# A change to a kernel

A Trainium2 kernel in raw Bass. Each change is traced through the code before it is run; then its result is given, and at the end why.

## The inputs

From the reference program:

~~~python
D_MODEL = 1024
BATCH = 1
SEQ = 512
DEPTH = 2
CTX_LEN = 256
GRID_W = 64
D_MIX = D_MODEL
ML_HEADS = 4
ML_DV = D_MIX // (2 * ML_HEADS)
ML_DK = ML_DV // 2
ML_CHUNK = 64
CONV_W = 5
NA_HEADS = 8
NA_DH = (D_MIX - ML_HEADS * ML_DV) // NA_HEADS
NA_WIN_H = 8
NA_WIN_W = 16
NA_QB = 16
NA_BAND_W = 2 * NA_WIN_W
ROPE_BASE = 10000.0
PEER_HEADS = 8
PEER_NKEYS = 128
PEER_EXPERTS = PEER_NKEYS * PEER_NKEYS
PEER_TOPK = 16
PEER_DKEY = 256
PEER_TB = 128
N_MOD = 6
ML_QK_W = 2 * ML_HEADS * ML_DK
ML_V_W = ML_HEADS * ML_DV
ML_G_W = 4 * ML_HEADS
NA_W = NA_HEADS * NA_DH
D_IN = ML_QK_W + 2 * ML_V_W + ML_G_W + 3 * NA_W
DEEPNORM_ALPHA = (2.0 * DEPTH) ** 0.25
DEEPNORM_BETA = (8.0 * DEPTH) ** -0.25
LN_EPS = 1e-5
kernel_name = 'hybrid_mlstm_natten_peer_dit'
_drawn_inputs = setup_inputs
def setup_inputs(seed: int = 0) -> dict:
    key = jax.random.key(seed)
    ks = jax.random.split(key, 20)
    f32 = jnp.float32
    def nrm(k, shape, scale):
        return scale * jax.random.normal(k, shape, f32)
    L = DEPTH
    gate_base = jnp.repeat(jnp.array([0.0, 3.0, 0.0, 3.0], f32), ML_HEADS)
    return {
        'x': nrm(ks[0], (BATCH, SEQ, D_MODEL), 1.0),
        'c': nrm(ks[1], (BATCH, D_MODEL), 1.0),
        'ctx': nrm(ks[2], (BATCH, CTX_LEN, D_MODEL), 1.0),
        'c_ctx': nrm(ks[3], (D_MODEL,), 1.0),
        'ada_w': nrm(ks[4], (L, D_MODEL, N_MOD * D_MODEL), D_MODEL ** -0.5),
        'ada_b': nrm(ks[5], (L, N_MOD * D_MODEL), 0.02),
        'w_in': nrm(ks[6], (L, D_MODEL, D_IN), D_MODEL ** -0.5),
        'b_gate': gate_base + nrm(ks[7], (L, ML_G_W), 0.1),
        'conv_w': nrm(ks[8], (L, CONV_W, ML_QK_W), CONV_W ** -0.5),
        'ml_norm_w': 1.0 + nrm(ks[9], (L, ML_V_W), 0.1),
        'na_rpb': nrm(ks[10], (L, NA_HEADS, 2 * NA_WIN_H - 1, 2 * NA_WIN_W - 1), 0.1),
        'w_out': nrm(ks[11], (L, D_MIX, D_MODEL), DEEPNORM_BETA * D_MIX ** -0.5),
        'ln1_w': 1.0 + nrm(ks[12], (L, D_MODEL), 0.1),
        'ln1_b': nrm(ks[13], (L, D_MODEL), 0.02),
        'peer_wq': nrm(ks[14], (L, D_MODEL, PEER_HEADS * PEER_DKEY), D_MODEL ** -0.5),
        'peer_keys': nrm(ks[15], (L, PEER_HEADS, 2, PEER_NKEYS, PEER_DKEY // 2), (PEER_DKEY // 2) ** -0.5),
        'peer_up': nrm(ks[16], (L, PEER_EXPERTS, D_MODEL), D_MODEL ** -0.5),
        'peer_down': nrm(ks[17], (L, PEER_EXPERTS, D_MODEL), DEEPNORM_BETA),
        'ln2_w': 1.0 + nrm(ks[18], (L, D_MODEL), 0.1),
        'ln2_b': nrm(ks[19], (L, D_MODEL), 0.02),
    }
def setup_inputs(seed=0):
    import zlib
    import numpy as np
    out = dict(_drawn_inputs(seed))
    spreads = {}
    factors = {'na_rpb': 4.967}
    for name, (base, spread) in spreads.items():
        noise = np.random.default_rng([zlib.crc32(name.encode()), seed]).standard_normal(out[name].shape)
        drawn = base * np.exp(spread * noise) if base else spread * noise
        out[name] = jnp.asarray(drawn.astype(out[name].dtype))
    for name, factor in factors.items():
        out[name] = (out[name] * factor).astype(out[name].dtype)
    return out
~~~

## The kernel

This version passes the check below. Parts that the changes do not touch are left out, as marked.

~~~python
from contextlib import ExitStack
import numpy as np
import concourse.bass as bass
# ... lines 4 to 9 stand in the diff
P = 128
D = 1024
KD = D // P
L = 2
CTX, SEQ = 256, 512
NT, NCT = (CTX + SEQ) // P, CTX // P
T = CTX + SEQ
GRID_W = 64
ROWS = SEQ // GRID_W
MLH, DV, DK = 4, 128, 64
NAH, DH = 8, 64
QB, BAND, WIN = 16, 32, 16
NBAND = GRID_W // QB
BAND_LO = [min(max(b * QB - WIN // 2, 0), GRID_W - BAND) for b in range(NBAND)]
LOC = ROWS * BAND
N_MOD = 6
SH1, SC1, G1, SH2, SC2, G2 = range(N_MOD)
D_IN = 3088
COL_ML, COL_V, COL_O, COL_G, COL_NQ, COL_NK, COL_NV = 0, 512, 1024, 1536, 1552, 2064, 2576
PH, NKEY, TOPK = 8, 128, 16
NEXP = NKEY * NKEY
ALPHA = (2.0 * L) ** 0.25
EPS = 1e-5
# ... lines 33 to 39 stand in the diff
    c[:, C_ID:C_ID + P] = np.eye(P)
    for m in range(P):
# ... lines 42 to 48 left out
    for b in range(NBAND):
# ... lines 50 to 53 left out
        c[:, C_MASK + b * LOC:C_MASK + (b + 1) * LOC] = np.tile(np.where(ok, 0.0, MASKED), (1, ROWS))
# ... lines 55 to 61 left out
    def __init__(self, eng, sem, token=None):
        self.eng, self.sem, self.token, self.n = eng, sem, token, 0
    def link(self, ins):
        self.n += 1
        ins.then_inc(self.sem, 1)
        self.eng.wait_ge(self.sem, self.n)
        return ins
    def restart(self):
        self.eng.sem_inc(self.token, 1)
        self.eng.sem_clear(self.sem)
        self.n = 0
def proj_jobs(l):
    q_ctx = l < L - 1
# ... lines 75 to 110 left out
def b_sources(j):
    return list(range(j, NCT)) if j < NCT else [0, 1] + list(range(j, NT))
def b_len(i, t0):
# ... lines 114 to 124 stand in the diff
    return max(n for n, j in enumerate(jobs) if j[0] == kind) + 1
# ... lines 126 to 128 left out
def ordinals(jobs):
    count, out = {"v": 0, "a": 0}, []
    for j in jobs:
# ... lines 132 to 148 stand in the diff
        iota = CN[:, C_IOTA:C_IOTA + TOPK]
        class Region:
            def __init__(self, at=0):
                self.at = at
            def __call__(self, *shape):
                n = int(np.prod(shape))
                v = arena[:, self.at:self.at + n]
                self.at += n
                assert self.at <= ARENA_W, self.at
                if len(shape) == 2:
                    return v.rearrange("p (a b) -> p a b", a=shape[0])
                if len(shape) == 3:
                    return v.rearrange("p (a b c) -> p a b c", a=shape[0], b=shape[1])
                return v
# ... lines 163 to 182 left out
        wtok_at = r.at
        wtok = r(2, KD, 512)
# ... lines 185 to 190 stand in the diff
        assert r.at <= sigo_at + NT * 512
        r = Region(vml_at)
        cvs = r(2, 776)
        rt = r(2, 512)
# ... lines 195 to 201 left out
        H = r(NT, 512)
# ... lines 203 to 210 left out
        WD = r(2, N_BLK)
        biasb = r(2, 4, LOC)
        prob = r(2, 512)
        probT = r(2, 512)
# ... lines 215 to 220 stand in the diff
        ln1r = r(2, D)
        tmp = r(2, D)
        lns = r(2, 2, 6)
# ... lines 224 to 254 stand in the diff
        gsum = r(PH)
        dots = r(TOPK)
        acts = r(TOPK)
# ... lines 258 to 263 stand in the diff
            if name not in sems:
                sems[name] = ctx.enter_context(nc.semaphore(name))
            return sems[name]
        barrier = sem("stage_barrier")
        bar_n = {}
        def meet(e, who):
            bar_n[who] = bar_n.get(who, 0) + 1
            e.drain()
            e.sem_inc(barrier, 1)
            e.wait_ge(barrier, 5 * bar_n[who])
            e.sem_inc(sem("stage_passed"), 1)
        def reset(e, who, scope, ch=None):
            if who == "dve":
                for name, x in sems.items():
                    if name.startswith(scope):
                        ins = e.sem_clear(x)
                ch.link(ins)
            meet(e, who)
# ... lines 282 to 285 left out
        def _(e):
            e.dma_start(sT[:], cT).then_inc(sem("c_loaded"), 16)
            e.dma_start(adab[0:2, :], ada_b.rearrange("(o l) n -> o (l n)", o=1).to_broadcast([2, L * N_MOD * D])).then_inc(sem("adab_loaded"), 16)
            for n in range(24):
                if n >= 3:
# ... lines 291 to 297 stand in the diff
                e.dma_start(mod_d[l], mod_v[0:2, l, :]).then_inc(sem("mod_stored"), 16)
            e.wait_ge(sem("mod_stored"), 16 * L)
            e.wait_ge(sem("x_loaded"), 16)
            e.wait_ge(sem("const_loaded"), 16)
            meet(e, "sp")
            for l in range(L):
                jobs = proj_jobs(l)
# ... lines 305 to 310 stand in the diff
                    col = (COL_V, COL_O, COL_NV)[n]
# ... lines 312 to 322 left out
                e.wait_ge(sem("L.proj_mm"), last_job(jobs, "X"))
# ... lines 324 to 327 left out
                e.dma_start(nwrow, ml_norm_w[l:l + 1, :].to_broadcast([P, 512])).then_inc(sem("L.nw_loaded"), 16)
                for h in range(MLH):
                    if h >= 2:
# ... lines 331 to 336 stand in the diff
                    e.dma_start(biasb[:, n % 2], bias[l, n // 2][:, 4 * (n % 2):4 * (n % 2) + 4, :]).then_inc(sem(f"L.bias_loaded{n % 2}"), 16)
                meet(e, "sp")
                e.dma_start(wo[:], w_out[l].rearrange("(k p) n -> p k n", p=P)).then_inc(sem("L.wo_loaded"), 16)
                for cnd in range(2):
# ... lines 341 to 358 stand in the diff
        @block.tensor
        def _(e):
            e.wait_ge(sem("silu_c"), 1)
            for n in range(24):
                e.wait_ge(sem(f"adaw_loaded{n % 3}"), 16 * (n // 3 + 1))
                if n >= 4:
                    e.wait_ge(sem("mod_row"), n - 3)
                for k in range(KD):
                    mm = e.matmul(ps[n % 4][0:2, :], sT[:, k, :], adaw[:, n % 3, k, :], start=(k == 0), stop=(k == KD - 1))
                mm.then_inc(sem("mod_mm"), 1)
            e.wait_ge(sem("mod_row"), 24)
            e.wait_ge(sem("const_loaded"), 16)
            for l in range(L):
                for c in range(N_MOD * KD):
                    mm = e.transpose(ps[4 + l][:, 2 * c:2 * c + 2], mod_v[0:2, l, c * P:(c + 1) * P], ident[0:2, 0:2])
                mm.then_inc(sem("modcol_t"), 1)
            e.wait_ge(sem("x_loaded"), 16)
            meet(e, "pe")
            for l in range(L):
# ... lines 378 to 505 left out
                for t in range(t0, NT):
# ... lines 507 to 509 left out
                    for hf in range(2):
                        for k in range(KD):
                            mm = e.matmul(ps[2 * (m % 4) + hf][:], mixT[:, k, t * P:(t + 1) * P], wo[:, k, hf * 512:(hf + 1) * 512],
# ... lines 513 to 577 stand in the diff
            ch = Chain(e, sem("act_chain"))
# ... lines 579 to 581 left out
            for l in range(L):
                q_ctx = l < L - 1
                t0 = 0 if q_ctx else NCT
                jobs = proj_jobs(l)
                n_conv = [0]
                def silu(c):
# ... lines 588 to 590 left out
                    if q_ctx or c >= 2:
                        e.activation(mlqk[:, c, 0:CTX], cvs[:, c % 2, 0:CTX], ACT.Silu).then_inc(sem("L.silu_ctx"), 1)
                    e.activation(ysil[:, c % 2, :], cvs[:, c % 2, 260:772], ACT.Silu).then_inc(sem("L.silu_done"), 1)
# ... lines 594 to 658 left out
                for n in range(len(att) + 1):
# ... lines 660 to 667 left out
                    if n >= 1:
# ... lines 669 to 673 left out
                        e.activation(probT[:, m % 2, a0:512], ps[2 + m % 2][:, a0:512], ACT.Copy).then_inc(sem("L.pT_ready"), 1)
                meet(e, "act")
                for t in range(t0, NT):
# ... lines 677 to 728 stand in the diff
            e.memset(epsc[:], EPS).then_inc(sem("eps_set"), 1)
            meet(e, "pool")
            for l in range(L):
                q_ctx = l < L - 1
# ... lines 733 to 737 left out
                for n in range(2 * NBAND):
# ... lines 739 to 741 left out
                    lat = uT[:, :, CTX:T].rearrange("p k (r w) -> p k r w", w=GRID_W)
# ... lines 743 to 770 stand in the diff
            ch = Chain(e, sem("dve_chain"))
            lc = Chain(e, sem("dve_loop_chain"), sem("dve_restarts"))
            e.wait_ge(sem("adab_loaded"), 16)
            for n in range(24):
                e.wait_ge(sem("mod_mm"), n + 1)
                one = 1.0 if (n % 12) // 2 in (SC1, SC2) else 0.0
                e.scalar_tensor_tensor(out=modrow[0:2, n * 512:(n + 1) * 512], in0=ps[n % 4][0:2, :], scalar=one,
                                       in1=adab[0:2, n * 512:(n + 1) * 512], op0=ALU.add, op1=ALU.add).then_inc(sem("mod_row"), 1)
# ... lines 779 to 782 left out
            for l in range(L):
                q_ctx = l < L - 1
# ... lines 785 to 823 left out
                for n, (kind, i, part, ev) in enumerate(jobs):
# ... lines 825 to 832 left out
                    bank = ps[n % 8]
                    width = SEQ if part == "x" else CTX
# ... lines 835 to 838 left out
                    if kind == "T":
                        ins = e.tensor_scalar(uT[:, i, tc], bank[:, 0:width], modcol[:, l, SC1 * KD + i, 1:2], modcol[:, l, SH1 * KD + i, 1:2], ALU.mult, ALU.add)
                    elif kind == "X":
# ... lines 842 to 849 stand in the diff
                        continue
# ... lines 851 to 967 left out
                for t in range(t0, NT):
# ... lines 969 to 979 left out
                    e.bn_aggr(mv, lns[:, 0].rearrange("p a b -> p (a b)")).then_inc(sem("L.var1"), 1)
# ... lines 981 to 983 left out
                    ch.link(e.tensor_scalar(w, w, mv[:, 0:1], sd[:, 1:2], ALU.subtract, ALU.mult))
# ... lines 985 to 998 stand in the diff
                        yield
                        for hf in range(2):
                            e.max_index(ti[:, hf, 0:8], tv[:, hf, 0:8], S[hf])
# ... lines 1002 to 1010 stand in the diff
                        lc.link(e.max(tv[:, 1, 8:16], sc[:, 1, :]))
# ... lines 1012 to 1038 left out
                            lc.link(e.tensor_reduce(e1[:, hf, :], o3, AX.X, ALU.add))
                            yield
# ... lines 1041 to 1068 stand in the diff
                                stage_index(un + 1, k // RING)
                            for _ in range(2):
                                next(steps, None)
# ... lines 1072 to 1120 stand in the diff
    from concourse import mybir as _mybir
    from concourse.bass_utils import run_bass_kernel_spmd as _run
    nc = _bacc.Bacc("TRN2", target_bir_lowering=False, num_devices=1)
    arrays = {}
    def inp(name, a):
        a = _np.ascontiguousarray(a)
        arrays[f"in_{name}"] = a
        return nc.dram_tensor(f"in_{name}", a.shape, _mybir.dt.from_np(a.dtype), kind="ExternalInput").ap()
# ... lines 1129 to 1134 left out
    row = k[None] // BAND - q[:, None] // QB + ROWS - 1
# ... lines 1136 to 1140 left out
    args = [
# ... lines 1142 to 1148 left out
        inp("ml_norm_w", i["ml_norm_w"]),
# ... lines 1150 to 1156 stand in the diff
        nc.dram_tensor("mod_rows", (L, 2, N_MOD * D), _mybir.dt.float32).ap(),
# ... lines 1158 to 1163 left out
~~~

## The check

Each version is built for the chip and then run in the instruction-level simulator with its race detector on. The run must end, and the outputs must be finite and agree with the reference within bounds. A version can fail by a data race, a semaphore race, a deadlock, NaN or inf, wrong values, a read of memory that it has not written, or a refusal by the build. The simulator fills memory that was never written with NaN and refuses most reads of bytes that still belong to an earlier tile.

## Change 1, to the kernel above

~~~diff
--- before.py
+++ after.py
@@ -4,6 +4,7 @@
 from concourse import mybir
 F32 = mybir.dt.float32
 U32 = mybir.dt.uint32
+BF16 = mybir.dt.bfloat16
 ALU = mybir.AluOpType
 ACT = mybir.ActivationFunctionType
 AX = mybir.AxisListType
@@ -33,7 +34,7 @@
 LOWEST = -3.0e38
 MASKED = -1.0e30
 RING = 8
-C_ID, C_ROT, C_TRI, C_IOTA, C_MASK, C_COS, C_SIN, C_END = 0, 128, 256, 512, 528, 1552, 2064, 2576
+C_ID, C_ROT, C_TRI, C_IOTA, C_KEEP, C_MASK, C_COS, C_SIN, C_END = 0, 128, 256, 512, 528, 528, 1552, 2064, 2576
 def shape_constants():
     c = np.zeros((P, C_END), np.float32)
     p = np.arange(P)
@@ -114,11 +115,8 @@
     if i < NCT:
         return SEQ + ((i + 1) * P if t0 == 0 else 0)
     return (i - 1) * P
-def segments(l):
-    return [(0, 0, NCT), (1, NCT, NT)] if l < L - 1 else [(1, NCT, NT)]
-def units_before(l, sg):
-    every = [(a, b) for a in range(L) for b in range(len(segments(a)))]
-    return PH * sum(segments(a)[b][2] - segments(a)[b][1] for a, b in every[:every.index((l, sg))])
+def tile_spans(l):
+    return [(0, 1), (1, 2), (2, NT - 1), (NT - 1, NT)] if l < L - 1 else [(0, NT - NCT - 1), (NT - NCT - 1, NT - NCT)]
 def attention_jobs(l):
     return [(b, h) for b in range(NBAND + (NCT if l < L - 1 else 0)) for h in range(NAH)]
 def last_job(jobs, kind):
@@ -132,17 +130,17 @@
         count[j[3]] += 1
         out.append(count[j[3]])
     return out
-def build(nc, xin, cT, consts, ada_w, ada_b, w_in, wg, bg, convw, ml_norm_w, bias, w_out, ln1, wq, keysT,
+def build(nc, xin, cT, consts, ada_w, ada_b, w_in, wg, bg, convw, ml_norm_w, bias, w_out, ln1, wqT, keysT,
           updown, ln2, mod_d, negm_d, out):
     with ExitStack() as ctx:
         def sb(name, shape, dt=F32):
             return ctx.enter_context(nc.sbuf_tensor(name, shape, dt))
         X = sb("X", [P, NT, D])
-        CN = sb("CN", [P, C_END])
+        CN = sb("CN", [P, C_KEEP])
         modcol = sb("modcol", [P, L, N_MOD * KD, 2])
         sT = sb("sT", [P, KD, 2])
         epsc = sb("epsc", [P, 1])
-        ARENA_W = 43800
+        ARENA_W = 45900
         arena = sb("arena", [P, ARENA_W])
         ident = CN[:, C_ID:C_ID + P]
         rot = CN[:, C_ROT:C_ROT + P]
@@ -185,6 +183,8 @@
         wgs = r(KD, 16)
         convs = r(4, 5)
         bgs = r(2)
+        cosr = r(SEQ)
+        sinr = r(SEQ)
         r = Region(sigo_at)
         raw = r(2, 776)
         ysil = r(2, 512)
@@ -215,6 +215,7 @@
         nmax = r(2)
         rsum = r(2)
         rinv = r(2)
+        masks = r(NBAND, LOC)
         r = Region()
         wo = r(KD, D)
         g1r = r(2, D)
@@ -224,31 +225,30 @@
         mv = r(2)
         sd = r(2)
         r = Region()
-        qT = r(2 * PH, T)
-        peer_top = r.at
-        puT = r(KD, T)
-        wqs = r(3, KD, P)
-        r = Region(peer_top)
+        wk = r(KD, 2 * PH * NKEY)
+        wk_flat = wk.rearrange("p k n -> p (k n)")
+        wq_at = r.at
         ring = r(RING, 2 * D)
-        keys = r(2 * PH, NKEY)
+        keys_at = r.at
         u = r(D)
+        u_next = r(D)
+        uTs = r(KD, P)
         sc2r, sh2r, g2r = r(D), r(D), r(D)
         ln2r = r(2, D)
         junk = r(D)
-        prod = r(2, D)
+        prod = junk.bitcast(BF16).rearrange("p (a d) -> p a d", a=2)
         diag = r(2, P)
-        qs = r(2, P)
         zero = r(P)
         idx16 = r(TOPK).bitcast(U32)
         sc = r(2, NKEY)
+        cand2 = sc.rearrange("p a b -> p (a b)")
         tv = r(2, TOPK)
         ti = r(2, TOPK).bitcast(U32)
         cand = r(256)
-        cand2 = r(256)
+        oh = cand
         tt = r(TOPK)
         pos = r(TOPK).bitcast(U32)
         hilo = r(2, TOPK).bitcast(U32)
-        oh = r(256)
         e1 = r(2, TOPK)
         eidx_all = r((NT + 1) * PH * TOPK).bitcast(U32)
         gate_all = r((NT + 1) * PH * TOPK)
@@ -258,6 +258,8 @@
         lns2 = r(2, 6)
         mv2 = r(2)
         sd2 = r(2)
+        wqs = Region(wq_at)(2 * PH, D)
+        keys = Region(keys_at)(2 * PH, NKEY)
         ps = [ctx.enter_context(nc.psum_tensor(f"ps{i}", [P, 512], F32)) for i in range(8)]
         sems = {}
         def sem(name):
@@ -291,7 +293,7 @@
                     e.wait_ge(sem("mod_mm"), n - 2)
                 e.dma_start(adaw[:, n % 3], ada_w[n // 12].rearrange("(k p) n -> p k n", p=P)[:, :, (n % 12) * 512:(n % 12 + 1) * 512]).then_inc(sem(f"adaw_loaded{n % 3}"), 16)
                 if n == 2:
-                    e.dma_start(CN[:], consts).then_inc(sem("const_loaded"), 16)
+                    e.dma_start(CN[:], consts[:, 0:C_KEEP]).then_inc(sem("const_loaded"), 16)
                     e.dma_start(X[:], xin.rearrange("(t p) d -> p t d", p=P)).then_inc(sem("x_loaded"), 16)
             e.wait_ge(sem("mod_row"), 24)
             for l in range(L):
@@ -305,6 +307,8 @@
                 e.dma_start(wgs[:], wg[l]).then_inc(sem("L.small_loaded"), 16)
                 e.dma_start(bgs[0:8, :], bg[l]).then_inc(sem("L.small_loaded"), 16)
                 e.dma_start(convs[:], convw[l]).then_inc(sem("L.small_loaded"), 16)
+                e.dma_start(cosr, consts[:, C_COS:C_COS + SEQ]).then_inc(sem("L.rotary_loaded"), 16)
+                e.dma_start(sinr, consts[:, C_SIN:C_SIN + SEQ]).then_inc(sem("L.rotary_loaded"), 16)
                 wv = w_in[l].rearrange("(k p) n -> p k n", p=P)
                 chunks = [COL_ML + c * P for c in range(4)] + [COL_NQ + c * P for c in range(4)] + [COL_NK + c * P for c in range(4)]
                 def load_tok(n):
@@ -331,6 +335,7 @@
                         e.wait_ge(sem("L.arg_ready"), (h - 1) * NT)
                     for d in range(2):
                         e.dma_start(negm[:, h % 2, d, :], negm_d[l, d, h:h + 1, :].to_broadcast([P, T])).then_inc(sem(f"L.negm_loaded{h % 2}"), 16)
+                e.dma_start(masks.rearrange("p a b -> p (a b)"), consts[:, C_MASK:C_MASK + NBAND * LOC]).then_inc(sem("L.masks_loaded"), 16)
                 for n in range(2 * NBAND):
                     if n >= 2:
                         e.wait_ge(sem("L.bias_used"), 4 * (n - 1))
@@ -341,18 +346,24 @@
                     e.dma_start(g1r[:, cnd], mod_d[l, cnd:cnd + 1, G1 * D:(G1 + 1) * D].to_broadcast([P, D])).then_inc(sem("L.row1_loaded"), 16)
                 e.dma_start(ln1r[:].rearrange("p a b -> p (a b)"), ln1[l:l + 1, :].to_broadcast([P, 2 * D])).then_inc(sem("L.row1_loaded"), 16)
                 meet(e, "sp")
-                for n in range(2 * PH):
-                    if n >= 3:
-                        e.wait_ge(sem("L.q_mm"), (n - 2) * (2 if l < L - 1 else 1))
-                    e.dma_start(wqs[:, n % 3], wq[l].rearrange("(k p) n -> p k n", p=P)[:, :, n * P:(n + 1) * P]).then_inc(sem(f"L.wq_loaded{n % 3}"), 16)
+                e.dma_start(keys[:], keysT[l]).then_inc(sem("L.keys_loaded"), 16)
+                for g in range(4):
+                    e.dma_start(wqs[:, 4 * g:4 * g + 4, :], wqT[l, g * 4 * P:(g + 1) * 4 * P, :].rearrange("(c p) d -> p c d", p=P)).then_inc(sem(f"L.wq_loaded{g}"), 16)
+                cnd = 0 if l < L - 1 else 1
+                def mod_row(dst, cnd, v, name):
+                    e.dma_start(dst, mod_d[l, cnd:cnd + 1, v * D:(v + 1) * D].to_broadcast([P, D])).then_inc(sem(name), 16)
+                mod_row(sc2r, cnd, SC2, "L.row2_loaded")
+                mod_row(sh2r, cnd, SH2, "L.row2_loaded")
+                mod_row(g2r, cnd, G2, "L.row2_loaded")
+                e.dma_start(ln2r[:].rearrange("p a b -> p (a b)"), ln2[l:l + 1, :].to_broadcast([P, 2 * D])).then_inc(sem("L.row2_loaded"), 16)
                 meet(e, "sp")
-                for sg, (cnd, t0, t1) in enumerate(segments(l)):
-                    e.dma_start(keys[:], keysT[l]).then_inc(sem("S.row2_loaded"), 16)
-                    for row, v in ((sc2r, SC2), (sh2r, SH2), (g2r, G2)):
-                        e.dma_start(row, mod_d[l, cnd:cnd + 1, v * D:(v + 1) * D].to_broadcast([P, D])).then_inc(sem("S.row2_loaded"), 16)
-                    e.dma_start(ln2r[:].rearrange("p a b -> p (a b)"), ln2[l:l + 1, :].to_broadcast([P, 2 * D])).then_inc(sem("S.row2_loaded"), 16)
-                    meet(e, "sp")
-                    reset(e, "sp", "S.")
+                if l < L - 1:
+                    e.wait_ge(sem("L.u_ready"), NCT)
+                    mod_row(sc2r, 1, SC2, "L.u_rows_changed")
+                    mod_row(sh2r, 1, SH2, "L.u_rows_changed")
+                    e.wait_ge(sem("L.acc_free"), NCT + 1)
+                    mod_row(g2r, 1, G2, "L.g_row_changed")
+                meet(e, "sp")
                 reset(e, "sp", "L.")
             e.dma_start(out[0].rearrange("(t p) d -> p t d", p=P), X[:, NCT:NT, :]).then_inc(sem("out_stored"), 16)
             e.wait_ge(sem("out_stored"), 16)
@@ -513,65 +524,66 @@
                                           start=(k == 0), stop=(k == KD - 1))
                     mm.then_inc(sem("L.y_ready"), 1)
                 meet(e, "pe")
-                n = 0
-                for k in range(KD):
-                    for part in range(0 if q_ctx else 1, 2):
-                        if n >= 8:
-                            e.wait_ge(sem("L.pu_evac"), n - 7)
-                        for a, t in enumerate(range(NCT) if part == 0 else range(NCT, NT)):
-                            mm = e.transpose(ps[n % 8][:, a * P:(a + 1) * P], X[:, t, k * P:(k + 1) * P], ident)
-                        mm.then_inc(sem("L.pu_mm"), 1)
-                        n += 1
-                e.wait_ge(sem("L.pu_evac"), n)
-                m = 0
-                for c in range(2 * PH):
-                    e.wait_ge(sem(f"L.wq_loaded{c % 3}"), 16 * (c // 3 + 1))
-                    for part in range(0 if q_ctx else 1, 2):
-                        if m >= 8:
-                            e.wait_ge(sem("L.q_evac"), m - 7)
-                        cols, width = (slice(0, CTX), CTX) if part == 0 else (slice(CTX, T), SEQ)
-                        for k in range(KD):
-                            mm = e.matmul(ps[m % 8][:, 0:width], wqs[:, c % 3, k, :], puT[:, k, cols], start=(k == 0), stop=(k == KD - 1))
-                        mm.then_inc(sem("L.q_mm"), 1)
-                        m += 1
+                e.wait_ge(sem("L.keys_loaded"), 16)
+                for n in range(4 * PH):
+                    c, j = n // 2, n % 2
+                    if n % 8 == 0:
+                        e.wait_ge(sem(f"L.wq_loaded{c // 4}"), 16)
+                    if n >= 8:
+                        e.wait_ge(sem(f"L.wk_evac_{'av'[j]}"), (n - 8) // 2 + 1)
+                    for k in range(4):
+                        mm = e.matmul(ps[n % 8][:, k * P:(k + 1) * P], wqs[:, c, (4 * j + k) * P:(4 * j + k + 1) * P], keys[:, c, :], start=True, stop=True)
+                    mm.then_inc(sem("L.wk_mm"), 1)
                 meet(e, "pe")
-                for sg, (cnd, ta, tb) in enumerate(segments(l)):
-                    nt = tb - ta
-                    keys_flat = keys[:].rearrange("p a b -> p (a b)")
-                    def key_scores(unit, h):
-                        e.wait_ge(sem("S.qs_ready"), unit + 1)
-                        e.sem_inc(sem("S.pe_token"), 1)
-                        e.wait_ge(sem("S.route_read"), unit + 1)
-                        for hf in range(2):
-                            mm = e.matmul(ps[2][:, hf * NKEY:(hf + 1) * NKEY], qs[:, hf, :], keys_flat[:, bass.ds((2 * h + hf) * NKEY, NKEY)], start=True, stop=True)
-                        mm.then_inc(sem("S.key_mm"), 1)
-                    def weigh(n, k):
-                        e.wait_ge(sem("S.diag_ready"), n + (k + 1))
-                        for hf in range(2):
-                            mm = e.matmul(ps[hf][:], diag[:, k % 2, :], ring[:, k % RING, D + hf * 512:D + (hf + 1) * 512],
-                                          start=False, stop=False, skip_group_check=True)
-                        mm.then_inc(sem("S.slot_done"), 1)
-                    def tile(t, route):
-                        e.wait_ge(sem("S.acc_free"), t + 1)
-                        for hf in range(2):
-                            e.matmul(ps[hf][:], zero, CN[:, C_COS:C_COS + 512], start=True, stop=False, skip_group_check=True)
-                        with e.Fori(0, PH) as h:
-                            if route:
-                                key_scores(t * PH + h + PH, h)
-                            for k in range(TOPK):
-                                weigh(t * (PH * TOPK) + h * TOPK, k)
-                        for hf in range(2):
-                            mm = e.matmul(ps[hf][:], zero, CN[:, C_COS:C_COS + 512], start=False, stop=True, skip_group_check=True)
-                        mm.then_inc(sem("S.acc_ready"), 1)
-                    e.wait_ge(sem("S.row2_loaded"), 80)
-                    e.wait_ge(sem("S.zero_set"), 2)
+                nt = NT - t0
+                def turn_u(t):
+                    e.wait_ge(sem("L.u_ready"), t + 1)
+                    for k in range(KD):
+                        mm = e.transpose(ps[4 + k // 4][:, (k % 4) * P:(k % 4 + 1) * P], u_next[:, k * P:(k + 1) * P], ident)
+                    mm.then_inc(sem("L.uT_mm"), 1)
+                def key_scores(unit, h, lead):
+                    if lead < 2 or unit >= 1:
+                        e.wait_ge(sem("L.route_read"), unit + 2 - lead)
+                    bank = ps[2 + (unit % 2 if lead == 2 else 0)]
+                    for k in range(KD):
+                        mm = e.matmul(bank[:, 0:2 * NKEY], uTs[:, k, :], wk_flat[:, bass.ds(h * (2 * NKEY) + k * (2 * PH * NKEY), 2 * NKEY)],
+                                      start=(k == 0), stop=(k == KD - 1))
+                    mm.then_inc(sem("L.key_mm"), 1)
+                def weigh(n, k):
+                    e.wait_ge(sem("L.diag_ready"), n + (k + 1))
+                    for hf in range(2):
+                        mm = e.matmul(ps[hf][:], diag[:, k % 2, :], ring[:, k % RING, D + hf * 512:D + (hf + 1) * 512],
+                                      start=False, stop=False, skip_group_check=True)
+                    mm.then_inc(sem("L.slot_done"), 1)
+                def tile(t, more):
+                    e.wait_ge(sem("L.acc_free"), t + 1)
+                    for hf in range(2):
+                        e.matmul(ps[hf][:], zero, ln2r[:, 0, 0:512], start=True, stop=False, skip_group_check=True)
+                    if more:
+                        turn_u(t + 1)
+                        e.wait_ge(sem("L.uT_ready"), t + 2)
+                        e.sem_inc(sem("pe_token"), 1)
                     with e.Fori(0, PH) as h:
-                        key_scores(h, h)
-                    with e.Fori(0, nt - 1) as t:
-                        tile(t, True)
-                    tile(nt - 1, False)
-                    meet(e, "pe")
-                    reset(e, "pe", "S.")
+                        if more:
+                            key_scores(t * PH + h + PH, h, 1)
+                        for k in range(TOPK):
+                            weigh(t * (PH * TOPK) + h * TOPK, k)
+                    for hf in range(2):
+                        mm = e.matmul(ps[hf][:], zero, ln2r[:, 0, 0:512], start=False, stop=True, skip_group_check=True)
+                    mm.then_inc(sem("L.acc_ready"), 1)
+                e.wait_ge(sem("L.row2_loaded"), 64)
+                e.wait_ge(sem("L.zero_set"), 2)
+                turn_u(0)
+                e.wait_ge(sem("L.uT_ready"), 1)
+                for h in range(PH):
+                    key_scores(h, h, 2)
+                for ta, tb in tile_spans(l):
+                    if tb - ta > 1:
+                        with e.Fori(ta, tb) as t:
+                            tile(t, True)
+                    else:
+                        tile(ta, tb < nt)
+                meet(e, "pe")
                 reset(e, "pe", "L.")
         @block.scalar
         def _(e):
@@ -677,52 +689,47 @@
                     e.wait_ge(sem("L.var1"), t - t0 + 1)
                     e.activation(sd[:, 0:1], mv[:, 1:2], ACT.Sqrt, bias=epsc[:, 0:1]).then_inc(sem("L.sd1"), 1)
                 meet(e, "act")
-                n = 0
-                for k in range(KD):
-                    for part in range(0 if q_ctx else 1, 2):
-                        tc, width = (slice(0, CTX), CTX) if part == 0 else (slice(CTX, T), SEQ)
-                        e.wait_ge(sem("L.pu_mm"), n + 1)
-                        e.activation(puT[:, k, tc], ps[n % 8][:, 0:width], ACT.Identity, scale=modcol[:, l, SC2 * KD + k, part:part + 1],
-                                     bias=modcol[:, l, SH2 * KD + k, part:part + 1]).then_inc(sem("L.pu_evac"), 1)
-                        n += 1
-                m = 0
-                for c in range(2 * PH):
-                    for part in range(0 if q_ctx else 1, 2):
-                        tc, width = (slice(0, CTX), CTX) if part == 0 else (slice(CTX, T), SEQ)
-                        e.wait_ge(sem("L.q_mm"), m + 1)
-                        e.activation(qT[:, c, tc], ps[m % 8][:, 0:width], ACT.Copy).then_inc(sem("L.q_evac"), 1)
-                        m += 1
+                for n in range(0, 4 * PH, 2):
+                    c = n // 2
+                    e.wait_ge(sem("L.wk_mm"), n + 1)
+                    e.activation(wk[:, 0:4, c * NKEY:(c + 1) * NKEY], ps[n % 8][:, :].rearrange("p (k n) -> p k n", k=4), ACT.Copy).then_inc(sem("L.wk_evac_a"), 1)
                 meet(e, "act")
-                for sg, (cnd, ta, tb) in enumerate(segments(l)):
-                    nt = tb - ta
-                    def stage_queries(unit, h, t):
-                        e.wait_ge(sem("S.key_mm"), unit + 1)
-                        e.sem_inc(sem("S.act_token"), 1)
-                        e.activation(qs[:], qT[:, bass.ds(2 * h, 2), bass.ds(t * P, P)], ACT.Copy).then_inc(sem("S.qs_ready"), 1)
-                    def gate_exp(t):
-                        e.wait_ge(sem("S.route_done"), t * PH + PH)
-                        e.sem_inc(sem("S.act_token"), 1)
-                        e.activation(gate_all[:, bass.ds(t * PH * TOPK, PH * TOPK)], gate_all[:, bass.ds(t * PH * TOPK, PH * TOPK)], ACT.Exp).then_inc(sem("S.gexp"), 1)
-                    def tile(t, route):
-                        with e.Fori(0, PH) as h:
-                            if route:
-                                stage_queries(t * PH + h + PH, h, t + (ta + 1))
-                            for k in range(TOPK):
-                                e.wait_ge(sem("S.dot_done"), t * (PH * TOPK) + h * TOPK + (k + 1))
-                                e.activation(acts[:, k:k + 1], dots[:, k:k + 1], ACT.Gelu_apprx_tanh).then_inc(sem("S.act_done"), 1)
-                        if route:
-                            gate_exp(t + 1)
-                        e.wait_ge(sem("S.var2"), t + 1)
-                        e.activation(sd2[:, 0:1], mv2[:, 1:2], ACT.Sqrt, bias=epsc[:, 0:1]).then_inc(sem("S.sd2"), 1)
-                    e.sem_inc(sem("S.key_mm"), 1)
+                nt = NT - t0
+                def keep_uT(t):
+                    e.wait_ge(sem("L.uT_mm"), t + 1)
+                    e.sem_inc(sem("act_token"), 1)
+                    e.wait_ge(sem("L.key_mm"), t * PH)
+                    e.sem_inc(sem("act_token"), 1)
+                    for j in range(2):
+                        ins = e.activation(uTs[:, 4 * j:4 * j + 4, :], ps[4 + j][:, :].rearrange("p (k n) -> p k n", k=4), ACT.Copy)
+                    ins.then_inc(sem("L.uT_ready"), 1)
+                def gate_exp(t):
+                    e.wait_ge(sem("L.route_done"), t * PH + PH)
+                    e.sem_inc(sem("act_token"), 1)
+                    e.activation(gate_all[:, bass.ds(t * PH * TOPK, PH * TOPK)], gate_all[:, bass.ds(t * PH * TOPK, PH * TOPK)], ACT.Exp).then_inc(sem("L.gexp"), 1)
+                def tile(t, more):
+                    if more:
+                        keep_uT(t + 1)
                     with e.Fori(0, PH) as h:
-                        stage_queries(h, h, ta)
-                    gate_exp(0)
-                    with e.Fori(0, nt - 1) as t:
-                        tile(t, True)
-                    tile(nt - 1, False)
-                    meet(e, "act")
-                    reset(e, "act", "S.")
+                        for k in range(TOPK):
+                            e.wait_ge(sem("L.dot_done"), t * (PH * TOPK) + h * TOPK + (k + 1))
+                            e.activation(acts[:, k:k + 1], dots[:, k:k + 1], ACT.Gelu_apprx_tanh).then_inc(sem("L.act_done"), 1)
+                    if more:
+                        gate_exp(t + 1)
+                    e.wait_ge(sem("L.var2"), t + 1)
+                    e.activation(sd2[:, 0:1], mv2[:, 1:2], ACT.Sqrt, bias=epsc[:, 0:1]).then_inc(sem("L.sd2"), 1)
+                e.wait_ge(sem("L.uT_mm"), 1)
+                for j in range(2):
+                    ins = e.activation(uTs[:, 4 * j:4 * j + 4, :], ps[4 + j][:, :].rearrange("p (k n) -> p k n", k=4), ACT.Copy)
+                ins.then_inc(sem("L.uT_ready"), 1)
+                gate_exp(0)
+                for ta, tb in tile_spans(l):
+                    if tb - ta > 1:
+                        with e.Fori(ta, tb) as t:
+                            tile(t, True)
+                    else:
+                        tile(ta, tb < nt)
+                meet(e, "act")
                 reset(e, "act", "L.")
         @block.gpsimd
         def _(e):
@@ -743,28 +750,27 @@
                     e.tensor_copy(ubT[:, n % 2].rearrange("p k (r w) -> p k r w", r=4),
                                   lat[:, :, 4 * a:4 * a + 4, BAND_LO[b]:BAND_LO[b] + BAND]).then_inc(sem("L.band_ready"), 1)
                 meet(e, "pool")
+                e.wait_ge(sem("L.masks_loaded"), 16)
                 for n in range(2 * NBAND):
                     e.wait_ge(sem(f"L.bias_loaded{n % 2}"), 16 * (n // 2 + 1))
                     for q in range(4):
-                        ins = e.tensor_tensor(biasb[:, n % 2, q, :], biasb[:, n % 2, q, :], CN[:, C_MASK + (n // 2) * LOC:C_MASK + (n // 2 + 1) * LOC], ALU.add)
+                        ins = e.tensor_tensor(biasb[:, n % 2, q, :], biasb[:, n % 2, q, :], masks[:, n // 2, :], ALU.add)
                     ins.then_inc(sem("L.bias_ready"), 1)
                 meet(e, "pool")
                 meet(e, "pool")
                 meet(e, "pool")
-                for sg, (cnd, ta, tb) in enumerate(segments(l)):
-                    nt = tb - ta
-                    e.sem_inc(sem("S.slot_done"), RING)
-                    with e.Fori(0, nt * PH) as un:
-                        for k in range(TOPK):
-                            if k % RING == 0:
-                                e.wait_ge(sem("S.idx_ready"), un * 2 + (k // RING + 1))
-                                e.sem_inc(sem("S.pool_token"), 1)
-                            e.wait_ge(sem("S.slot_done"), un * TOPK + (k + 1))
-                            e.sem_inc(sem("S.pool_token"), 1)
-                            e.indirect_dma_start(ring[:, k % RING, :], None, updown,
-                                                 bass.IndirectOffsetOnAxis(ap=idx16[:, k:k + 1], axis=0)).then_inc(sem(f"rows{k % RING}"), 16)
-                    meet(e, "pool")
-                    reset(e, "pool", "S.")
+                nt = NT - (0 if q_ctx else NCT)
+                e.sem_inc(sem("L.slot_done"), RING)
+                with e.Fori(0, nt * PH) as un:
+                    for k in range(TOPK):
+                        if k % RING == 0:
+                            e.wait_ge(sem("L.idx_ready"), un * 2 + (k // RING + 1))
+                            e.sem_inc(sem("pool_token"), 1)
+                        e.wait_ge(sem("L.slot_done"), un * TOPK + (k + 1))
+                        e.sem_inc(sem("pool_token"), 1)
+                        e.indirect_dma_start(ring[:, k % RING, :], None, updown,
+                                             bass.IndirectOffsetOnAxis(ap=idx16[:, k:k + 1], axis=0)).then_inc(sem(f"rows{k % RING}"), 16)
+                meet(e, "pool")
                 reset(e, "pool", "L.")
         @block.vector
         def _(e):
@@ -842,8 +848,10 @@
                         ins = e.tensor_copy(gcol, bank[:, 0:4 * NT * 8])
                     elif kind == "R":
                         e.wait_ge(sem("L.silu_done"), i + 1)
-                        e.tensor_tensor(rt[:, 0, :], ysil[:, i % 2, :], CN[:, C_COS:C_COS + SEQ], ALU.mult)
-                        ch.link(e.tensor_tensor(rt[:, 1, :], bank[:], CN[:, C_SIN:C_SIN + SEQ], ALU.mult))
+                        if i == 0:
+                            e.wait_ge(sem("L.rotary_loaded"), 32)
+                        e.tensor_tensor(rt[:, 0, :], ysil[:, i % 2, :], cosr, ALU.mult)
+                        ch.link(e.tensor_tensor(rt[:, 1, :], bank[:], sinr, ALU.mult))
                         ch.link(e.tensor_tensor(mlqk[:, i, CTX:T], rt[:, 0, :], rt[:, 1, :], ALU.add))
                         e.sem_inc(sem("L.rope_done"), 1)
                         e.sem_inc(sem("L.proj_evac_v"), 1)
@@ -985,14 +993,19 @@
                     ch.link(e.tensor_tensor(w, w, ln1r[:, 0, :], ALU.mult))
                     ch.link(e.tensor_tensor(X[:, t, :], w, ln1r[:, 1, :], ALU.add))
                 meet(e, "dve")
+                for n in range(1, 4 * PH, 2):
+                    c = n // 2
+                    e.wait_ge(sem("L.wk_mm"), n + 1)
+                    e.tensor_copy(wk[:, 4:8, c * NKEY:(c + 1) * NKEY], ps[n % 8][:, :].rearrange("p (k n) -> p k n", k=4)).then_inc(sem("L.wk_evac_v"), 1)
                 meet(e, "dve")
-                for sg, (cnd, ta, tb) in enumerate(segments(l)):
-                    nt = tb - ta
+                if True:
+                    nt = NT - t0
+                    u_before = 0 if l == 0 else PH * NT
                     UN = TOPK
-                    def route(un):
-                        e.wait_ge(sem("S.key_mm"), un + 2)
-                        e.sem_inc(sem("S.dve_token"), 1)
-                        S = [ps[2][:, hf * NKEY:(hf + 1) * NKEY] for hf in range(2)]
+                    def route(un, bank=2):
+                        e.wait_ge(sem("L.key_mm"), un + 1)
+                        e.sem_inc(sem("L.dve_token"), 1)
+                        S = [ps[bank][:, hf * NKEY:(hf + 1) * NKEY] for hf in range(2)]
                         e.max(tv[:, 0, 0:8], S[0])
                         yield
                         lc.link(e.max(tv[:, 1, 0:8], S[1]))
@@ -1002,9 +1015,9 @@
                             yield
                         e.match_replace(sc[:, 0, :], tv[:, 0, 0:8], S[0], LOWEST)
                         yield
-                        e.match_replace(sc[:, 1, :], tv[:, 1, 0:8], S[1], LOWEST).then_inc(sem("S.route_read"), 1)
-                        e.wait_ge(sem("S.route_read"), un + 2)
-                        e.sem_inc(sem("S.dve_token"), 1)
+                        e.match_replace(sc[:, 1, :], tv[:, 1, 0:8], S[1], LOWEST).then_inc(sem("L.route_read"), 1)
+                        e.wait_ge(sem("L.route_read"), un + 2)
+                        e.sem_inc(sem("L.dve_token"), 1)
                         yield
                         e.max(tv[:, 0, 8:16], sc[:, 0, :])
                         yield
@@ -1041,28 +1054,28 @@
                         lc.link(e.tensor_scalar(e1[:, 0, :], e1[:, 0, :], float(NKEY), float(l * NEXP), ALU.mult, ALU.add))
                         yield
                         e.tensor_tensor(eidx_all[:, bass.ds(un * UN, UN)], e1[:, 0, :], e1[:, 1, :], ALU.add)
-                        e.tensor_scalar(gate_all[:, bass.ds(un * UN, UN)], tt, tt[:, 0:1], None, ALU.subtract).then_inc(sem("S.route_done"), 1)
-                        e.wait_ge(sem("S.route_done"), un + 1)
+                        e.tensor_scalar(gate_all[:, bass.ds(un * UN, UN)], tt, tt[:, 0:1], None, ALU.subtract).then_inc(sem("L.route_done"), 1)
+                        e.wait_ge(sem("L.route_done"), un + 1)
                         yield
                     def stage_index(un, half):
-                        e.tensor_copy(idx16[:, 8 * half:8 * half + 8], eidx_all[:, bass.ds(un * UN + 8 * half, 8)]).then_inc(sem("S.idx_ready"), 1)
+                        e.tensor_copy(idx16[:, 8 * half:8 * half + 8], eidx_all[:, bass.ds(un * UN + 8 * half, 8)]).then_inc(sem("L.idx_ready"), 1)
                     def gate_norm(t):
-                        e.wait_ge(sem("S.gexp"), t + 1)
+                        e.wait_ge(sem("L.gexp"), t + 1)
                         g = gate_all[:, bass.ds(t * PH * TOPK, PH * TOPK)].rearrange("p (h k) -> p h k", h=PH)
                         lc.restart()
                         lc.link(e.tensor_reduce(gsum, g, AX.X, ALU.add))
                         lc.link(e.reciprocal(gsum, gsum))
                         lc.link(e.tensor_tensor(g, g, gsum.unsqueeze(2).to_broadcast([P, PH, TOPK]), ALU.mult))
                     def make_diag(un, k):
-                        e.wait_ge(sem("S.act_done"), un * UN + (k + 1))
-                        e.wait_ge(sem("S.slot_done"), un * UN + (k - 1 + RING))
-                        e.tensor_scalar(diag[:, k % 2, :], ident, acts[:, k:k + 1], gate_all[:, bass.ds(un * UN + k, 1)], ALU.mult, ALU.mult).then_inc(sem("S.diag_ready"), 1)
+                        e.wait_ge(sem("L.act_done"), un * UN + (k + 1))
+                        e.wait_ge(sem("L.slot_done"), un * UN + (k - 1 + RING))
+                        e.tensor_scalar(diag[:, k % 2, :], ident, acts[:, k:k + 1], gate_all[:, bass.ds(un * UN + k, 1)], ALU.mult, ALU.mult).then_inc(sem("L.diag_ready"), 1)
                     def unit(t, h, steps):
                         un = t * PH + h
                         lc.restart()
                         for k in range(TOPK):
-                            e.wait_ge(sem(f"rows{k % RING}"), un * 32 + (32 * units_before(l, sg) + 16 * (k // RING + 1)))
-                            e.tensor_tensor_reduce(prod[:, k % 2, :], ring[:, k % RING, 0:D], u, 1.0, 0.0, ALU.mult, ALU.add, dots[:, k:k + 1]).then_inc(sem("S.dot_done"), 1)
+                            e.wait_ge(sem(f"rows{k % RING}"), un * 32 + (32 * u_before + 16 * (k // RING + 1)))
+                            e.tensor_tensor_reduce(prod[:, k % 2, :], ring[:, k % RING, 0:D], u, 1.0, 0.0, ALU.mult, ALU.add, dots[:, k:k + 1]).then_inc(sem("L.dot_done"), 1)
                             if k >= 1:
                                 make_diag(un, k - 1)
                             if k % RING == RING - 1:
@@ -1072,49 +1085,66 @@
                         for _ in steps:
                             pass
                         make_diag(un, TOPK - 1)
-                    def tile(t, more):
-                        xt = X[:, bass.ds(t + ta, 1), :]
+                    def modulate(t):
+                        e.wait_ge(sem("L.uT_mm"), t)
+                        e.sem_inc(sem("dve_token"), 1)
+                        lc.link(e.tensor_tensor(u_next, X[:, bass.ds(t + t0, 1), :].rearrange("p a d -> p (a d)"), sc2r, ALU.mult))
+                        e.tensor_tensor(u_next, u_next, sh2r, ALU.add).then_inc(sem("L.u_ready"), 1)
+                    def tile(t, more, static_first, late):
+                        xt = X[:, bass.ds(t + t0, 1), :]
                         lc.restart()
-                        lc.link(e.tensor_tensor(u, xt.rearrange("p a d -> p (a d)"), sc2r, ALU.mult))
-                        lc.link(e.tensor_tensor(u, u, sh2r, ALU.add))
+                        lc.link(e.tensor_copy(u, u_next))
+                        if more:
+                            if l < L - 1 and not static_first:
+                                e.wait_ge(sem("L.u_rows_changed"), 32)
+                            modulate(t + 1)
                         with e.Fori(0, PH) as h:
                             unit(t, h, route(t * PH + h + PH) if more else iter(()))
                         if more:
                             gate_norm(t + 1)
-                        e.wait_ge(sem("S.acc_ready"), t + 1)
+                        if l < L - 1 and late:
+                            e.wait_ge(sem("L.g_row_changed"), 16)
+                        e.wait_ge(sem("L.acc_ready"), t + 1)
                         lc.restart()
                         for hf in range(2):
                             c = slice(hf * 512, (hf + 1) * 512)
                             ins = e.tensor_tensor(junk[:, c], ps[hf][:], g2r[:, c], ALU.mult)
-                        ins.then_inc(sem("S.acc_free"), 1)
-                        e.wait_ge(sem("S.acc_free"), t + 2)
+                        ins.then_inc(sem("L.acc_free"), 1)
+                        e.wait_ge(sem("L.acc_free"), t + 2)
                         lc.link(e.scalar_tensor_tensor(out=junk, in0=xt.rearrange("p a d -> p (a d)"), scalar=ALPHA, in1=junk, op0=ALU.mult, op1=ALU.add))
                         e.bn_stats(lns2[:, 0, :], junk[:, 0:512])
                         lc.link(e.bn_stats(lns2[:, 1, :], junk[:, 512:D]))
-                        e.bn_aggr(mv2, lns2.rearrange("p a b -> p (a b)")).then_inc(sem("S.var2"), 1)
-                        e.wait_ge(sem("S.sd2"), t + 1)
+                        e.bn_aggr(mv2, lns2.rearrange("p a b -> p (a b)")).then_inc(sem("L.var2"), 1)
+                        e.wait_ge(sem("L.sd2"), t + 1)
                         lc.link(e.reciprocal(sd2[:, 1:2], sd2[:, 0:1]))
                         lc.link(e.tensor_scalar(junk, junk, mv2[:, 0:1], sd2[:, 1:2], ALU.subtract, ALU.mult))
                         lc.link(e.tensor_tensor(junk, junk, ln2r[:, 0, :], ALU.mult))
                         lc.link(e.tensor_tensor(xt.rearrange("p a d -> p (a d)"), junk, ln2r[:, 1, :], ALU.add))
-                    e.memset(zero, 0.0).then_inc(sem("S.zero_set"), 1)
-                    e.memset(eidx_all[:, nt * PH * UN:nt * PH * UN + UN], 0).then_inc(sem("S.zero_set"), 1)
-                    e.sem_inc(sem("S.route_read"), 1)
-                    e.sem_inc(sem("S.acc_free"), 1)
-                    with e.Fori(0, PH) as h:
+                    e.memset(zero, 0.0).then_inc(sem("L.zero_set"), 1)
+                    e.memset(eidx_all[:, nt * PH * UN:nt * PH * UN + UN], 0).then_inc(sem("L.zero_set"), 1)
+                    e.sem_inc(sem("L.route_read"), 1)
+                    e.sem_inc(sem("L.acc_free"), 1)
+                    e.wait_ge(sem("L.row2_loaded"), 64)
+                    lc.restart()
+                    lc.link(e.tensor_tensor(u_next, X[:, t0, :], sc2r, ALU.mult))
+                    e.tensor_tensor(u_next, u_next, sh2r, ALU.add).then_inc(sem("L.u_ready"), 1)
+                    e.wait_ge(sem("L.u_ready"), 1)
+                    for h in range(PH):
                         lc.restart()
-                        for _ in route(h):
+                        for _ in route(h, 2 + h % 2):
                             pass
+                        if h == 0:
+                            stage_index(0, 0)
+                            stage_index(0, 1)
                     gate_norm(0)
-                    stage_index(0, 0)
-                    stage_index(0, 1)
-                    e.wait_ge(sem("S.row2_loaded"), 80)
-                    with e.Fori(0, nt - 1) as t:
-                        tile(t, True)
-                    tile(nt - 1, False)
+                    for ta, tb in tile_spans(l):
+                        if tb - ta > 1:
+                            with e.Fori(ta, tb) as t:
+                                tile(t, True, False, ta >= NCT)
+                        else:
+                            tile(ta, tb < nt, ta == 0, ta >= NCT)
                     meet(e, "dve")
-                    reset(e, "dve", "S.", ch)
-                reset(e, "dve", "L.", ch)
+                    reset(e, "dve", "L.", ch)
 def kernel(**inputs):
     import numpy as _np
     import concourse.bacc as _bacc
@@ -1150,7 +1180,7 @@
         inp("bias", _np.stack(spread, 1)),
         inp("w_out", i["w_out"]),
         inp("ln1", _np.concatenate([i["ln1_w"], i["ln1_b"]], -1)),
-        inp("wq", i["peer_wq"]),
+        inp("wq", i["peer_wq"].transpose(0, 2, 1)),
         inp("keys", i["peer_keys"].reshape(L, 2 * PH, NKEY, P).transpose(0, 3, 1, 2)),
         inp("updown", _np.concatenate([i["peer_up"].reshape(L * NEXP, D), i["peer_down"].reshape(L * NEXP, D)], -1)),
         inp("ln2", _np.concatenate([i["ln2_w"], i["ln2_b"]], -1)),
~~~

### Trace

1. The hunks in order.
   - Names: BF16; C_KEEP = 528; `tile_spans` replaces `segments` and `units_before`.
   - Space: CN is cut to 528 columns and the arena grows to 45900.
   - Regions: cosr, sinr and masks are new. The last region gets wk, u_next and uTs, with prod on junk, cand2 on sc, oh on cand, wqs on ring, and keys on u and u_next.
   - Sync: rotary and mask loads; keys, wqT and row loads; row changes for layer 0.
   - Tensor: wk products, turn_u, key_scores, tile.
   - Scalar: wk evacuation, keep_uT, gate_exp.
   - Pool: masks, and one gather loop.
   - Vector: rope operands, wk evacuation, route banks, modulate, tile.
   - Host: wq transposed.

2. Does SBUF hold it? Arena 45900*4 = 183600, X 24576, CN 2112, modcol 768, sT 64, epsc 4: 211124 bytes. The Trainium skill's SBUF page gives about 208 KiB usable, 212992. It fits.

3. Last region, in floats:
   - wk ends at 16384, ring 32768, u 33792, u_next 34816, uTs 35840.
   - The three rows end at 38912, ln2r 40960, junk 41984, diag 42240, zero 42368, idx16 42384, sc 42640.
   - tv and ti end at 42704, cand 42960, tt and pos 42992, hilo and e1 43056.
   - eidx_all and gate_all, 896 each, end at 44848. The small tail stays near 44900, under 45900.
   - wqs, 16*1024 from 16384, ends at 32768. keys, 2048 from there, ends at 34816, so it covers u and u_next only.

4. Could a gather or u_next overwrite wqs or keys early? Every engine meets after the wk stage, and `meet` drains first. Gathers and u_next writes come after that meet. The row loads in the wk stage land at 35840 to 40960, outside both.

5. Do the barrier counts agree? After the wo stage each engine has one meet for wk, one after the tiles and one in reset "L.". Pool's three consecutive meets end at the wk one, then come one after the gathers and the reset. Equal.

6. wk products. n = 0 uses bank 0 (scalar), n = 1 bank 1 (vector). n = 8 waits `wk_evac_a` 1, which is n = 0; n = 31 waits `wk_evac_v` 12, which is n = 23, bank 7. `wq_loaded` is tested at n = 0, 8, 16, 24 for groups 0 to 3. Each bank holds four single start/stop products in disjoint columns, so clearing the bits hurts none. c = 2h+hf puts column h*256+hf*128 in wk, and `h * (2 * NKEY) + k * (2 * PH * NKEY)` reads exactly that with stride 2048. The host transpose puts the key dimension on partitions, as keys has it.

7. Banks 2 and 3 in the prologue. `route_read` starts at 1. Unit 1 waits 1 and takes bank 3. Unit 2 waits 2, so route 0 has read bank 2. Unit 7 waits 7, so route 5 has left bank 3. In the tiles unit 8 waits 9, so route 7 is done, and takes bank 2, where `route` looks by default. Route 8 waits `key_mm` 9; the old extra increment on key_mm is removed along with its +2 wait.

8. u_next and uTs. In tile 0, `modulate(1)` waits uT_mm 1, gives u_ready 2. Tensor waits u_ready 2, transposes into banks 4 and 5, gives uT_mm 2. Scalar waits uT_mm 2 and key_mm 8 before rewriting uTs, so every earlier key product has finished, then uT_ready 2 releases tensor. At t = 4 the values are u_ready 6, uT_mm 6, key_mm 40, uT_ready 6. At t = 5 `more` is false.

9. Does the next `tensor_copy(u, u_next)` read an unfinished write? modulate's last write is unlinked. The Trainium skill's vector page says program order alone does not make such a read safe. Here u_ready leads to uT_mm, uT_ready and key_mm, which route waits for within the same tile. Closed.

10. Row changes, layer 0. Sync waits u_ready 2, both context tiles modulated, then rewrites sc2r and sh2r. Tile 0 has static_first and skips the wait; tile 1 waits u_rows_changed 32, two full DMAs, before modulate(2). g2r waits acc_free 3: the seed 1 plus tiles 0 and 1. Tiles from ta = 2 wait 16. No cycle: acc_free 3 needs only tiles 0 and 1. Layer 1 loads row 1 at once, and spans (0,3), (3,4) cover nt = 4.

11. rows semaphores survive layers. Layer 0 has 48 units at 32 each; `u_before` = 48 in layer 1. Matches. The unscoped tokens are never waited on.

12. Early `stage_index(0, ...)` follows route(0), whose closing route_done wait covers its index write. The gathers use ring slots freed by the `slot_done` seed of 8. Padding at nt*PH*UN is memset and eidx_all has 49 units.

13. Do the aliases collide? prod is bf16, 2048 elements in 4096 bytes, the size of junk. A unit's last product is awaited through dot_done, act_done and make_diag before junk is written, and the final junk read is linked before the next tile. The accumulator dots stays fp32. cand2 on sc and oh on cand depend partly on omitted route lines; the printed use of oh is the late one-hot sum, after selection. Those omitted lines cannot settle more.

14. The zero products now read `ln2r[:, 0, 0:512]`. Four row loads give 64 and tensor waits 64 and zero_set 2, so the operand is written and finite.

15. Rotary rows: two loads give 32, and vector waits 32 at i = 0. Masks: pool waits 16 before adding; both operands are SBUF. The base addresses of these regions stand in omitted lines, but each buffer is appended after its own region's others, and masks loads in biasb's stage.

16. SP waits in the tile stage precede its own meet, and all its DMAs there are waited on by vector before the clears in reset, so no late increment of theirs meets a clear.

17. Weighing: no step reached a failure. The riskiest new access is the rewriting of uTs during running tiles, closed by `e.wait_ge(sem("L.key_mm"), t * PH)`. Residual doubt lies in the omitted route lines behind the aliases and in the bf16 view. The forecast is a pass.

Verdict before the run: it passes the check (chance of passing: 77 in 100).

### Result

The version passed the check.

## Why change 1 passed

A near version failed with a semaphore race:

~~~text
SemaphoreRace: PE (I-2293) waits for semaphore $133 L.wq_loaded0 >= 16, which can be met by SP (I-189) (incremented it to 16) and also by SP (I-201) (incremented it to 64): on hardware the wait may pass after either.
~~~

From that version to this one:

~~~diff
--- before.py
+++ after.py
@@ -348,6 +348,6 @@
                 meet(e, "sp")
                 e.dma_start(keys[:], keysT[l]).then_inc(sem("L.keys_loaded"), 16)
-                for c in range(2 * PH):
-                    e.dma_start(wqs[:, c, :], wqT[l, c * P:(c + 1) * P, :]).then_inc(sem(f"L.wq_loaded{c % 4}"), 16)
+                for g in range(4):
+                    e.dma_start(wqs[:, 4 * g:4 * g + 4, :], wqT[l, g * 4 * P:(g + 1) * 4 * P, :].rearrange("(c p) d -> p c d", p=P)).then_inc(sem(f"L.wq_loaded{g}"), 16)
                 cnd = 0 if l < L - 1 else 1
                 def mod_row(dst, cnd, v, name):
@@ -528,6 +528,6 @@
                 for n in range(4 * PH):
                     c, j = n // 2, n % 2
-                    if j == 0:
-                        e.wait_ge(sem(f"L.wq_loaded{c % 4}"), 16 * (c // 4 + 1))
+                    if n % 8 == 0:
+                        e.wait_ge(sem(f"L.wq_loaded{c // 4}"), 16)
                     if n >= 8:
                         e.wait_ge(sem(f"L.wk_evac_{'av'[j]}"), (n - 8) // 2 + 1)
~~~

The change preloads all the wqs pieces at once, so a load's semaphore could easily stop saying which piece has landed. It stays right because each group has one load and its own semaphore: `.then_inc(sem(f"L.wq_loaded{g}"), 16)`, awaited once, when `n % 8 == 0`, by `e.wait_ge(sem(f"L.wq_loaded{c // 4}"), 16)`. Only one increment can reach 16.

The near version sent sixteen loads over four semaphores, `c % 4`. `L.wq_loaded0` therefore took c = 0, 4, 8 and 12, up to 64, with no wait between the loads. The message shows it: the PE wait for 16 could be met by SP (I-189), to 16, and by SP (I-201), to 64; these are likely c = 0 and c = 12.

The kernel before the change also reused `wq_loaded{n % 3}`, but from the fourth load SP first waited on `L.q_mm`, so the earlier load had been consumed.

The rule comes from the message and from the Trainium skill's DMA page: loads in flight that share a semaphore can fill each other's count, so a partial total does not name the load that landed.

On a chip. No chip run of this version is shown, and a pass in the simulator leaves that open.

The trace in hindsight. Step 6 decided the wqs loads, pairing groups 0 to 3 with waits at n = 0, 8, 16 and 24, but it did not say that each semaphore has a single load, which is what the near version lacked. Step 12 is false in "eidx_all has 49 units": `(NT + 1) * PH * TOPK` is 896, or 56 units of 16, though the padding unit 48 still fits. Step 13 leaned on left-out route lines and step 15 on left-out base addresses; the pass settles, for the simulator, the doubts about the aliases and the bf16 view.

To carry over. When a change issues many DMA loads up front in place of a gated ring, check for each wait below a semaphore's final total whether a later ungated load on the same semaphore could also meet it.
